# A change to a kernel

A Trainium2 kernel in raw Bass for eight cores. Each change is traced through the code before it is run; then its result is given, and at the end why.

## The inputs

From the reference program:

~~~python
D_MODEL = 1024
BATCH = 8
SEQ = 2048
DEPTH = 4
DEC_BATCH = 128
DEC_SEQ = 8
PAST_LEN = 16384
PAGE_SIZE = 128
POOL_WINDOWS = (2, 4, 8, 16)
N_POOL_GROUPS = len(POOL_WINDOWS)
POOL_GROUP_DIM = D_MODEL // 8
WIDTH_A = N_POOL_GROUPS * POOL_GROUP_DIM
POOL_BUF = max(POOL_WINDOWS) - 1
CHUNK = 128
N_SGU_HEADS = 8
SGU_HEAD_DIM = D_MODEL // N_SGU_HEADS
WIDTH_B = N_SGU_HEADS * SGU_HEAD_DIM
D_FF = 4 * D_MODEL
D_IN = WIDTH_A + 2 * WIDTH_B + 2 * D_MODEL
EPS = 1e-6
kernel_name = "pool_sgu_gated_hybrid_step"
def setup_inputs(seed: int = 0) -> dict:
    key = jax.random.key(seed)
    ks = jax.random.split(key, 24)
    f32 = jnp.float32
    def nrm(k, shape, scale):
        return jax.random.normal(k, shape, f32) * scale
    return {
        "x_prompt": nrm(ks[0], (BATCH, SEQ, D_MODEL), 1.0),
        "x_sample": nrm(ks[1], (DEC_BATCH, DEC_SEQ, D_MODEL), 1.0),
        "state_pool": nrm(ks[2], (DEPTH, DEC_BATCH, POOL_BUF, WIDTH_A), 1.0),
        "w_in": nrm(ks[3], (DEPTH, D_MODEL, D_IN), D_MODEL ** -0.5),
        "w_pool_grp": nrm(ks[4], (DEPTH, N_POOL_GROUPS, POOL_GROUP_DIM, POOL_GROUP_DIM), POOL_GROUP_DIM ** -0.5),
        "pool_scale": 1.0 + nrm(ks[5], (DEPTH, WIDTH_A), 0.1),
        "w_spatial": nrm(ks[6], (DEPTH, N_SGU_HEADS, CHUNK, CHUNK), 0.1),
        "b_spatial": 1.0 + nrm(ks[7], (DEPTH, N_SGU_HEADS, CHUNK), 0.1),
        "ln_v_g": 1.0 + nrm(ks[8], (DEPTH, WIDTH_B), 0.05),
        "ln_v_b": nrm(ks[9], (DEPTH, WIDTH_B), 0.02),
        "w_branch_a": nrm(ks[10], (DEPTH, WIDTH_A, D_MODEL), WIDTH_A ** -0.5),
        "w_branch_b": nrm(ks[11], (DEPTH, WIDTH_B, D_MODEL), WIDTH_B ** -0.5),
        "w_out": nrm(ks[12], (DEPTH, D_MODEL, D_MODEL), D_MODEL ** -0.5),
        "w_up": nrm(ks[13], (DEPTH, D_MODEL, D_FF), D_MODEL ** -0.5),
        "w_down": nrm(ks[14], (DEPTH, D_FF, D_MODEL), D_FF ** -0.5),
        "g_pre_mix": 1.0 + nrm(ks[15], (DEPTH, D_MODEL), 0.05),
        "g_post_mix": 1.0 + nrm(ks[16], (DEPTH, D_MODEL), 0.05),
        "g_pre_ffn": 1.0 + nrm(ks[17], (DEPTH, D_MODEL), 0.05),
        "g_post_ffn": 1.0 + nrm(ks[18], (DEPTH, D_MODEL), 0.05),
    }
~~~

## The kernel

This version passes the check below. Parts that the changes do not touch are left out, as marked.

~~~python
import numpy as np
from contextlib import ExitStack
import concourse.bass as bass
import concourse.mybir as mybir
from concourse.bass_utils import run_bass_kernel_spmd
F32 = mybir.dt.float32
BF16 = mybir.dt.bfloat16
AF = mybir.ActivationFunctionType
ALU = mybir.AluOpType
D = 1024
DEPTH = 4
NCORES = 8
SEQ = 2048
EPS = 1e-6
TMAX = 768
# ... lines 16 to 22 stand in the diff
ENGINES = ("pe", "act", "dve", "pool", "sp")
SL_A, SL_U, SL_V, SL_BA, SL_GA, SL_GB, SL_WO, SL_UP, SL_DN = 0, 1, 3, 5, 6, 8, 12, 14, 22
SL_US = 30
B11, B21, B12, B22 = 0, 2, 4, 6
# ... lines 27 to 33 stand in the diff
class Layer:
    def __init__(self, L):
        self.L, self.bi, self.l = L, L // DEPTH, L % DEPTH
        p0, npr, samp = BLOCKS[self.bi]
        self.npr, self.samp = npr, samp
        self.T = npr + (128 if samp else 0)
        self.NT = self.T // 128
        self.NP = self.NT // 2
        self.H = 128 * self.NP
        self.SBASE = 15 + npr
        self.first, self.last = L == 0, self.l == DEPTH - 1
# ... lines 45 to 51 stand in the diff
        self.mt = [list(range(self.M)), list(range(self.M, self.NT))]
        self.ffn = [(0, self.H), (self.H, self.T - self.H)]
        self.ft = [list(range(self.NP)), list(range(self.NP, self.NT))]
        used = [self.xs(i) for i in range(self.NT)] + ([self.xs(self.NT), SPK] if samp else [])
        self.free = [k for k in range(NX) if k not in used]
    def xs(self, i):
        return (6 * self.bi + i) % NX
    def late(self, i):
        return self.l == 0 and self.bi > 0 and i > 2
    def is_s(self, i):
        return self.samp and i == self.NT - 1
    def half(self, i):
# ... lines 64 to 77 stand in the diff
    return 0.17 + N / 1200.0
def dve_us(N, rate=1):
    return 0.15 + N / 960.0 / rate
SUMMED = {"C22": ["B12-B22"], "Y": ["B21-B11"], "X": ["B11+B22"], "C12": ["B12+B11"], "C21": ["B21+B22"]}
class Plan:
    def __init__(self):
        self.order = {e: [] for e in ENGINES}
        self.clk = {e: 0.0 for e in ENGINES}
# ... lines 86 to 88 left out
        self.free_at = {}
        self.there = {}
# ... lines 91 to 95 left out
    def put(self, e, us, ready, *step):
        end = max(self.clk[e], ready) + us
        self.clk[e] = end - (0.08 if e == "dve" else 0.0)
        self.order[e].append(step)
        self.when[step] = end + (0.26 if e == "pe" else 0.1)
        return self.when[step]
    def dma(self, e, us, lat, *step):
        self.clk[e] += 0.55 if e == "pool" else 0.05
        self.tdma = max(self.clk[e], self.tdma) + us
        self.order[e].append(step)
        return self.tdma + lat
# ... lines 107 to 128 left out
        while self.chains:
            self.advance(min(self.chains, key=lambda c: c[0]))
# ... lines 131 to 142 stand in the diff
        for s in slabs:
            while (L, s) not in self.there:
                self.load_next()
# ... lines 146 to 153 left out
        return [("htc", L, nk, i) for i in tiles]
# ... lines 155 to 206 left out
    def begin(self):
# ... lines 208 to 214 left out
        def first():
# ... lines 216 to 232 left out
        for what in ("cols", "invcnt", "bmask"):
# ... lines 234 to 248 left out
        for half in halves:
# ... lines 250 to 260 left out
        for half in halves:
# ... lines 262 to 275 left out
        for kind, c0, w in segs:
# ... lines 277 to 328 left out
    def up_group(self, y, j, n):
        N = y.ffn[n][1]
        self.need(y.L, SL_UP + j // 4)
        r = self.mm(mm_us(8, N), "up", y.L, j, n, after=self.normed("f", y.L, y.ft[n]))
        r = self.evac(r, N, "up", y.L, j, n)
# ... lines 334 to 344 stand in the diff
        after = {1: self.normed("f", L, y.ft[0]), 2: [("seedb", L, i)], 3: [("seede", L, i), ("tsum", L, 4)],
                 4: [("j22", L, i), ("tsum", L, 4)], 5: [("tsum", L, 1)], 6: [("seedb", L, i), ("tsum", L, 2)],
                 7: [("seede", L, i), ("tsum", L, 3)]}[k]
# ... lines 348 to 356 left out
    def st_relu(self, y, i):
        self.put("act", 0.19 + 2 * y.H * 0.000845, 0.0, "ur", y.L, i)
    def st_squares(self, y, s):
# ... lines 360 to 366 stand in the diff
        for jj in range(3):
            self.up_group(y, jj, 0)
# ... lines 369 to 372 left out
        for i, k in ((3, 1), (1, 2), (2, 2), (3, 2)):
            self.st(y, i, k)
# ... lines 375 to 380 stand in the diff
                self.need_norm("f", L, y.ft[1])
                for jj in range(3):
                    self.up_group(y, jj, 1)
# ... lines 384 to 407 left out
            if 3 < i < NQ - 1:
                self.st(y, i + 1, 1)
# ... lines 410 to 415 stand in the diff
                self.up_tile(y, s)
# ... lines 417 to 431 stand in the diff
        L = 0 if y is None else y.nxt
        if phase == 0:
            self.put("dve", dve_us(1024, 2), 0.0, "wmt", L)
# ... lines 435 to 440 left out
    def layer(self, y):
        L = y.L
# ... lines 443 to 504 left out
        for j in range(8):
# ... lines 506 to 529 left out
            if y.samp and j == 4:
                self.dma("sp", 1.5, 2.0, "svs", L)
# ... lines 532 to 537 stand in the diff
                self.branch_b(y, j, 1)
        for i in range(y.M, y.NT):
# ... lines 540 to 545 left out
    def up_plain(self, y):
        L = y.L
        self.need_norm("f", L, y.ft[0])
# ... lines 549 to 556 stand in the diff
            for jj in range(4):
                self.up_group(y, s8 * 4 + jj, 1)
            if y.nxt is not None:
# ... lines 560 to 567 stand in the diff
        if y.nxt is not None:
            self.dma("sp", 1.5, 2.0, "g", y.nxt, "pre_m")
        for s8 in range(4, 8):
# ... lines 571 to 578 stand in the diff
        for q in halves:
            self.need(y.L, SL_DN + o + q, SL_DN + a + q, SL_DN + b + q)
            self.put("dve", 2.28, 0.0, "wsum", y.L, what, o + q)
    def prod(self, y, name, p, w, parts=range(4)):
        for part in parts:
# ... lines 584 to 587 left out
            after = [{"C22": ("zcopy", y.L, p), "C11": ("yz", y.L, p), "C12": ("xc", y.L, p),
                      "C21": ("wseed", y.L, p)}.get(name)]
            after += [("wsum", y.L, summed, w + q) for summed in SUMMED.get(name, ())]
# ... lines 591 to 598 stand in the diff
            self.pace()
            self.pump()
            r = self.put("pe", mm_us(8, 512), 0.0, "std", y.L, half, part)
# ... lines 602 to 611 left out
    def down(self, y):
        L, NP = y.L, y.NP
# ... lines 614 to 629 left out
        for p in range(NP):
# ... lines 631 to 635 left out
            self.put("act", 0.8, r, "dsq", L, "C22", p)
            if p == 0:
# ... lines 638 to 657 stand in the diff
            r = self.put("dve", 0.69, r, "dog", L, "C11", p)
            self.put("act", 0.8, r, "dsq", L, "C11", p)
# ... lines 660 to 721 left out
    def tick(self, name, inc, *key):
        self.total[name] = self.total.get(name, 0) + inc
        self.table[key] = (name, self.total[name])
        return self.sem[name], inc
    def due(self, engine, *keys):
        out = []
        if not self.dry:
            for key in keys:
                name, value = self.table[key]
                if self.covered.get((engine, name), 0) < value:
                    self.covered[engine, name] = value
                    out.append((self.sem[name], value))
        return out
class Dry:
    def then_inc(self, sem, n):
        return self
# ... lines 738 to 741 left out
class Banks:
    def __init__(self):
        self.of, self.before = {}, {}
# ... lines 745 to 747 left out
    def take(self, freed_by, *key, at=None):
# ... lines 749 to 753 left out
            self.next = (b + 1) % 8
        before = self.tenant.get(b)
# ... lines 756 to 764 stand in the diff
    nc = bass.Bass("TRN2", target_bir_lowering=False, dynamic_dma_scratch_size=8192)
    def din(name, shape):
        return nc.dram_tensor(name, shape, F32, kind="ExternalInput").ap()
    def dout(name, shape):
        return nc.dram_tensor(name, shape, F32, kind="ExternalOutput").ap()
    xp = din("xp", [SEQ, D])
    xs = din("xs", [128, D])
    sp_in = din("sp", [DEPTH, 128, 960])
    wslab = din("wslab", [DEPTH, NSLAB, 128, 4096])
# ... lines 774 to 782 left out
    yp = dout("yp", [SEQ, D])
    ys = dout("ys", [128, D])
# ... lines 785 to 792 stand in the diff
    es = ExitStack()
    with es:
# ... lines 795 to 797 left out
        tick, due = C.tick, C.due
# ... lines 799 to 805 left out
        wslot = [sb(f"wslot{i}", [128, 4096], BF16) for i in range(NSLOT)]
# ... lines 807 to 813 left out
        nb = [sb(f"nb{i}", [128, 512], F32) for i in range(3)]
        hst = [sb(f"hst{i}", [128, 1024], BF16) for i in range(3)]
        sp5b = sb("sp5", [128, 768], F32)
# ... lines 817 to 837 left out
        class View:
            def __init__(self, y):
                T = y.T
# ... lines 841 to 854 left out
                self.P5 = R1[:, 0:8 * y.H].bitcast(BF16).rearrange("p (c t) -> p c t", c=16)
                f32 = R2[:, 0:32 * T].bitcast(F32).rearrange("p (c t) -> p c t", c=32)
                self.og22 = [f32[:, 16 + 4 * p:20 + 4 * p, 0:128] for p in range(y.NP)]
# ... lines 858 to 866 stand in the diff
        spare = R2[:, 32 * TS:32 * TS + 4096].bitcast(F32)
        bb32, vsamp = spare[:, 0:1024], spare[:, 1024:2048]
        gb32 = x[:, LAYERS[8].xs(5), :]
# ... lines 870 to 876 left out
        def og12(y, p):
            return q4(og0[:, 3 + p, :]) if y.last else q4(x[:, y.free[p], 0:512])
# ... lines 879 to 885 stand in the diff
        def up_weights(L, j, c):
            return quarters(L, SL_UP + j // 4)[c // 4, j % 4 // 2][:, c % 4, 128 * (j % 2):128 * (j % 2) + 128]
        def slab(L, s, kc):
# ... lines 889 to 906 stand in the diff
            return views[y.bi].stage[:, i - 3, :] if nk == "m" and y.late(i) else x[:, y.xs(i), :]
        def x_dram(y, i, sample, prompt):
            r0 = BLOCKS[y.bi][0] + 128 * i
            return sample if y.is_s(i) else prompt[r0:r0 + 128, :]
        def spent(L, s):
            y = LAYERS[L]
            if s >= SL_US:
                return [("mm", "st", L, 2 * (s - SL_US) - 1, 3)]
            if s == SL_A:
                return [("mm", "a", L, 1, 3)]
            if s < SL_V:
                return [("mm", "u", L, 1, 4 * (s - SL_U) + 3)]
            if s < SL_BA:
                return [("mm", "v", L, y.NT - (2 if y.early and s == SL_V else 1), s - SL_V)]
            if s == SL_BA:
                return [("mm", "ba", L, 7, 1)]
            if s < SL_GB:
                return [("mm", "ga", L, 4 * (s - SL_GA) + 3, 1)]
            if s < SL_WO:
                return [("mm", "bb" if (s - SL_GB) % 2 else "gb", L, 4 * ((s - SL_GB) // 2) + 3, 1)]
            if s < SL_UP:
                return [("mm", "out", L, y.NT - 1, 3)]
# ... lines 929 to 942 stand in the diff
                banks.before[key] = before
# ... lines 944 to 947 left out
            for kind, L, *k in plan["pe"]:
                y = LAYERS[L]
                V = views[y.bi]
# ... lines 951 to 1078 left out
                elif kind == "up":
# ... lines 1080 to 1088 left out
                    m.then_inc(*tick("matmuls", 1, "mm", "up", L, j, n))
                elif kind == "st":
                    i, prod = k
                    a11, a12, a22, sums, _, _ = quad(L, i)
                    (s, _) = y.quads[i]
                    h, T = V.hT, V.tsum
                    if prod == 1:
                        pacc = bank(("c11", L, i), "A", L, i, at=(at_a, at_f, at_e, at_a)[i] if i < 4 else at_a)
                        w, t, waits = a11, h[:, 0:4, V.lo], [dma_at(L, SL_UP + s)] + [("htc", L, "f", i) for i in y.ft[0]]
                    elif prod == 2:
                        pacc = ps[banks.of["A", L, i]]
# ... lines 1100 to 1115 stand in the diff
                    for v in due("pe", *waits):
                        pe.wait_ge(*v)
# ... lines 1118 to 1121 left out
                    m.then_inc(*tick("matmuls", 1, "mm", "st", L, i, prod))
# ... lines 1123 to 1145 left out
                elif kind == "cm":
# ... lines 1147 to 1154 left out
                    m.then_inc(*tick("matmuls", 1, "mm", "cm", L, h0))
# ... lines 1156 to 1158 left out
                        ptile = bank(("dog", L, "S", hf), "S", L, hf)
# ... lines 1160 to 1167 left out
                elif kind == "dn":
                    name, t, part = k
                    q, k0 = part // 2, 4 * (part % 2)
                    fT, lo, hi = V.fT, V.lo, V.hi
# ... lines 1172 to 1197 left out
                    at, src, wq, summed = {
# ... lines 1199 to 1214 left out
                    m.then_inc(*tick("matmuls", 1, "mm", "dn", L, name, t, part))
                    if name == "C21" and t == y.NP - 1 and part == 3:
                        banks.held.clear()
        def scalar_program(act):
# ... lines 1219 to 1229 left out
            for kind, L, *k in plan["act"]:
                y = LAYERS[L]
                V = views[y.bi]
# ... lines 1233 to 1295 left out
                elif kind == "up":
# ... lines 1297 to 1300 left out
                    copy_out(ps[banks.of["up", L, j, n]][:, 0:N], V.fT[:, j, n0:n0 + N], func=AF.Relu).then_inc(
                        *tick("scalar_out", 1, "ev", "up", L, j, n))
                elif kind == "seedb":
                    (i,) = k
                    before = banks.before["B", L, i]
                    for w in due("act", ("mm", "st", L, i, 1), *([before] if before else [])):
                        act.wait_ge(*w)
                    copy_out(ps[banks.of["A", L, i]][:, 0:y.H], ps[banks.of["B", L, i]][:, 0:y.H]).then_inc(
# ... lines 1309 to 1316 stand in the diff
                    (i,) = k
                    before = banks.before["E", L, i]
                    for w in due("act", ("mm", "st", L, i, 6), *([before] if before else [])):
                        act.wait_ge(*w)
                    copy_out(ps[banks.of["B", L, i]][:, 0:y.H], ps[banks.of["E", L, i]][:, 0:y.H]).then_inc(
                        *tick("scalar_out", 1, "seede", L, i))
                elif kind in ("c11", "c21"):
# ... lines 1324 to 1328 left out
                    copy_out(p[:, 0:y.H], V.fT[:, f, V.lo], func=AF.Relu).then_inc(*tick("scalar_out", 1, kind, L, i))
# ... lines 1330 to 1342 left out
                elif kind == "zcopy":
                    (t,) = k
                    for w in due("act", ("mm", "dn", L, "Z", t, 3), *[("mm", "tp", L, "f", i) for i in range(y.NT)]):
                        act.wait_ge(*w)
# ... lines 1347 to 1354 stand in the diff
                    (t,) = k
                    for w in due("act", ("xyz", L, t), ("dsq", L, "C11", t)):
# ... lines 1357 to 1359 left out
                elif kind == "dsq":
                    name, t = k
                    src, behind, i, ci = {
# ... lines 1363 to 1367 left out
                    square(ps[banks.of[src, L, t]][:, :], i, ci, "dsq", L, name, t).then_inc(*tick("scalar_out", 1, "dsq", L, name, t))
        def sg_read(w, L, j, n):
            return ("ev", "ba", L, j, n) if w == "ga" else ("gated", L, j, n)
        def vector_program(dve):
            def multiply(out, a, b):
                return dve.tensor_tensor(out=out, in0=a, in1=b, op=ALU.mult)
            def add(out, a, b, op=ALU.add):
                return dve.tensor_tensor(out=out, in0=a, in1=b, op=op)
            psc_by, fix_by = {}, {}
            for kind, L, *k in plan["dve"]:
                y = LAYERS[L]
                V = views[y.bi]
# ... lines 1380 to 1408 left out
                elif kind == "pool":
# ... lines 1410 to 1422 left out
                    if what == "sum" and s == 0:
# ... lines 1424 to 1426 left out
                        add(part(tmp[0], -14, wd + 14), ext(-14, wd + 14), ext(-15, wd + 14)).then_inc(
                            *tick("vector_out", 1, "sum", L, n, g, seg, 0))
                    elif what == "sum":
# ... lines 1430 to 1433 left out
                        add(part(oth, lo, wd - lo), part(cur, lo, wd - lo), part(cur, lo - sh, wd - lo)).then_inc(
# ... lines 1435 to 1441 left out
                    elif what == "diff":
# ... lines 1443 to 1448 left out
                        dve.scalar_tensor_tensor(out=out, in0=part(tmp[g % 2], 0, wd), scalar=1.0 / (2 << g), in1=ext(0, wd),
                                                 op0=ALU.mult, op1=ALU.subtract).then_inc(
                            *tick("vector_out", 1, "diff", L, n, g, seg))
                    else:
# ... lines 1453 to 1455 left out
                        add(V.dT[:, g, 0:15], t3x[:, 0:15], ext(0, 15), ALU.subtract).then_inc(
# ... lines 1457 to 1518 left out
                elif kind == "bb":
# ... lines 1520 to 1528 left out
                    add(m2, m2, p).then_inc(*tick("vector_out", 1, "ev", "bb", L, j, n))
# ... lines 1530 to 1536 left out
                elif kind == "xum":
# ... lines 1538 to 1541 left out
                    dve.scalar_tensor_tensor(out=xt, in0=V.og[:, i, :], scalar=stt[:, i, 3:4], in1=xt, op0=ALU.mult,
                                             op1=ALU.add).then_inc(*tick("vector_out", 1, "xum", L, i))
# ... lines 1544 to 1550 left out
                elif kind == "htc":
# ... lines 1552 to 1555 left out
                    dve.tensor_copy(out=V.hT[:, :, i * 128:(i + 1) * 128],
                                    in_=p.rearrange("p (c t) -> p c t", c=8)).then_inc(
                        *tick("vector_out", 1, "htc", L, nk, i))
                elif kind == "ssum":
# ... lines 1560 to 1579 stand in the diff
                    (i,) = k
                    f1, f2 = quad(L, i)[4:]
# ... lines 1582 to 1584 left out
                    add(V.fT[:, f, V.hi], p[:, 0:y.H], sp5[i % 2][:, 0:y.H]).then_inc(*tick("vector_out", 1, kind, L, i))
                elif kind == "up" and y.fast and k[0] > 3:
# ... lines 1587 to 1591 left out
                    multiply(f, f, f).then_inc(*tick("vector_out", 1, "up", L, j, n))
                elif kind == "up":
# ... lines 1594 to 1598 left out
                    multiply(f, f, f).then_inc(*tick("vector_out", 1, "up", L, j, n))
# ... lines 1600 to 1610 left out
                elif kind == "cm":
# ... lines 1612 to 1614 left out
                    add(Cm[:, h0:h0 + 4, :], q4(ps[banks.of["cm", L, h0]][:, :]), par(L)[2][h0 // 4]).then_inc(
                        *tick("vector_out", 1, "cm", L, h0))
                elif kind == "asum":
                    what, c = k
                    f, lo, hi = V.fT, V.lo, V.hi
# ... lines 1620 to 1643 left out
                    m.then_inc(*tick("vector_out", 1, "asum", L, what, c))
                elif kind == "wsum":
                    what, o = k
# ... lines 1647 to 1660 left out
                    add(slot(L, SL_DN + o)[:, :], slot(L, SL_DN + a + q)[:, :], slot(L, SL_DN + b + q)[:, :], op).then_inc(
                        *tick("vector_out", 1, "wsum", L, what, o))
                elif kind == "yz":
# ... lines 1664 to 1666 left out
                    add(hst32[t], ps[banks.of["Y", L, t]][:, :], hst32[t], ALU.subtract).then_inc(
                        *tick("vector_out", 1, "yz", L, t))
                elif kind == "c22c11":
# ... lines 1670 to 1672 left out
                    add(nb[t][:, :], nb[t][:, :], ps[banks.of["Y", L, t]][:, :], ALU.subtract).then_inc(
                        *tick("vector_out", 1, "c22c11", L, t))
                elif kind == "xyz":
# ... lines 1676 to 1679 left out
                    add(p, p, hst32[t]).then_inc(*tick("vector_out", 1, "xyz", L, t))
                elif kind == "xc":
# ... lines 1682 to 1685 left out
                    add(p, p, nb[t][:, :]).then_inc(*tick("vector_out", 1, "xc", L, t))
                elif kind == "dog":
                    name, t = k
                    src, behind, hf, out = {
# ... lines 1690 to 1695 left out
                        dve.wait_ge(*w)
                    if L and name in ("C22", "S"):
# ... lines 1698 to 1706 stand in the diff
                            dve.wait_ge(*w)
                    multiply(out, q4(ps[banks.of[src, L, t]][:, :]), q4(gpost[:, 512 * hf:512 * hf + 512])).then_inc(
                        *tick("vector_out", 1, "dog", L, name, t))
                elif kind == "xuf":
# ... lines 1711 to 1717 left out
                    for hf, (src, made) in enumerate(parts):
# ... lines 1719 to 1721 left out
                        dve.scalar_tensor_tensor(out=xt, in0=src, scalar=stt[:, i, 3:4], in1=xt, op0=ALU.mult,
                                                 op1=ALU.add).then_inc(
                            *tick("vector_out", 1, *(("xuf", L, i) if hf else ("xuf0", L, i))))
        def gpsimd_program(pool):
# ... lines 1726 to 1729 left out
            for kind, L, *k in plan["pool"]:
                y = LAYERS[L]
                if kind == "const":
                    (what,) = k
                    out = {"ident": ident16, "tril": trilT, "rep": rep16}[what]
                    pool.dma_start(out=out[:], in_=consts[what]).then_inc(*tick(what + "_in", 16, "const", what))
# ... lines 1736 to 1758 stand in the diff
                elif kind == "par":
                    raw16, lnb16, _ = par(L)
# ... lines 1761 to 1773 left out
                elif kind == "nrs":
# ... lines 1775 to 1777 left out
                    plus_eps(stt[:, i, 5:6], stt[:, i, 4:5]).then_inc(*tick("gpsimd_out", 1, "neps", L, nk, i))
                    for w in due("pool", ("neps", L, nk, i)):
                        pool.wait_ge(*w)
                    rsqrt(stt[:, i, 5:6]).then_inc(*tick("gpsimd_out", 1, "nrs", L, nk, i))
                elif kind == "vrs":
# ... lines 1783 to 1785 left out
                    plus_eps(vrs[:, i:i + 1], vmv[:, i, 1:2]).then_inc(*tick("gpsimd_out", 1, "veps", L, i))
                    for w in due("pool", ("veps", L, i)):
                        pool.wait_ge(*w)
                    rsqrt(vrs[:, i:i + 1]).then_inc(*tick("gpsimd_out", 1, "vrs", L, i))
                elif kind in ("mrs", "frs"):
                    (i,) = k
                    if kind == "mrs":
                        sums = [("osq", L, i, 0), ("osq", L, i, 1)]
                    elif i < y.NP:
                        sums = [("dsq", L, "C11", i), ("dsq", L, "C12", i)]
                    elif i < 2 * y.NP:
                        sums = [("dsq", L, "C21", i - y.NP), ("dsq", L, "C22", i - y.NP)]
                    else:
                        sums = [("dsq", L, "S", 0), ("dsq", L, "S", 1)]
                    for w in due("pool", *sums):
                        pool.wait_ge(*w)
                    plus_eps(stt[:, i, 2:3], stt[:, i, 0:1]).then_inc(*tick("gpsimd_out", 1, kind + "e", L, i))
                    for w in due("pool", (kind + "e", L, i)):
                        pool.wait_ge(*w)
                    pool.tensor_tensor(out=stt[:, i, 3:4], in0=stt[:, i, 1:2], in1=stt[:, i, 2:3], op=ALU.add).then_inc(
# ... lines 1806 to 1808 left out
                    rsqrt(stt[:, i, 3:4]).then_inc(*tick("gpsimd_out", 1, kind, L, i))
                elif kind == "svs":
# ... lines 1811 to 1819 left out
                    m.then_inc(*tick("gpsimd_out", 1, "svs", L, j))
        def sync_program(sp):
            def x_free(y, i):
                if y.bi == 0:
                    return []
                z = LAYERS[y.L - 1]
# ... lines 1826 to 1832 stand in the diff
                    (i,) = k
                    for w in due("sp", *x_free(y, i)):
# ... lines 1835 to 1853 stand in the diff
                        sp.wait_ge(*w)
                    sp.dma_start(out=views[y.bi].stage[:, i - 3, :], in_=x_dram(y, i, xs, xp)).then_inc(
                        *tick(f"late_in{i - 3}", 16, "xstage", L, i))
                elif kind == "g":
# ... lines 1858 to 1866 left out
                    out, sem = (gpre, "gpre_in") if what[:3] == "pre" else (gpost, "gpost_in")
                    sp.dma_start(out=out[:], in_=gammas[what][y.l:y.l + 1, :].broadcast_to([128, 1024])).then_inc(
                        *tick(sem, 16, "g", L, what))
                elif kind == "sconst":
                    (what,) = k
                    out = {"cols": colsb[:], "invcnt": invcnt[:].rearrange("p g w -> p (g w)"), "bmask": bmask[:]}[what]
                    sp.dma_start(out=out, in_=consts[what]).then_inc(*tick(what + "_in", 16, "sconst", what))
# ... lines 1874 to 1914 left out
                elif kind == "ystore":
# ... lines 1916 to 1918 left out
                    sp.dma_start(out=x_dram(y, i, ys, yp), in_=x[:, y.xs(i), :]).then_inc(
# ... lines 1920 to 1958 left out
        for half in range(2):
# ... lines 1960 to 1996 left out
        sp = state_pool[:, 16 * c:16 * (c + 1)].reshape(DEPTH, 16, 15, 4, 128)
# ... lines 1998 to 2010 left out
~~~

## The check

Each version is built for the chip and then run in the instruction-level simulator with its race detector on. The run must end, and the outputs must be finite and agree with the reference within bounds. A version can fail by a data race, a semaphore race, a deadlock, NaN or inf, wrong values, a read of memory that it has not written, or a refusal by the build. The simulator fills memory that was never written with NaN and refuses most reads of bytes that still belong to an earlier tile. The race detector takes semaphore waits and drains, with what follows from them, as order. Queue order serves between TensorE's matmuls and transposes, except in the row-tile case below; on another engine it does not order a compute instruction's write after an earlier compute instruction's read, whatever the distance. It also counts as data races, when nothing orders them, two engines on one PSUM bank and 32-partition quadrant, reads included; two matmuls from different row tiles of one tiling mode into one bank and quadrant; and two Pool instructions in which different Q7 cores both read or both write the same 16 partitions, the cores being counted from each operand's start partition. A wait on an engine's compute instruction covers its earlier compute instructions. Most reads of SBUF or PSUM bytes last written under another tensor's name are refused, padding included.

## Change 1, to the kernel above

~~~diff
--- before.py
+++ after.py
@@ -16,7 +16,7 @@
 BLOCKS = [(0, 768, False), (768, 768, False), (1536, 512, True)]
 NSLAB = 30
 NQ = 14
-NSUM = 10
+FAST_BLOCKS = (0, 1)
 NSLOT = 8
 AW = 896
 NX = 9
@@ -27,7 +27,9 @@
 MIX_ORDER = list(range(SL_UP))
 EARLY_ORDER = [SL_V, SL_A, SL_U, SL_U + 1, SL_V + 1] + list(range(SL_BA, SL_UP))
 FIRST_ORDER = [0, 1, 2, 3, 4, 6, 5] + list(range(7, SL_UP))
-UP_READING = [SL_UP] + [s + k for k in range(1, 8) for s in (SL_UP, SL_US)]
+UP_FIRST = [SL_US + 1, SL_UP + 1, SL_UP, SL_UP + 2, SL_UP + 3, SL_US + 2, SL_UP + 4, SL_UP + 5, SL_UP + 6, SL_US + 3,
+            SL_UP + 7, SL_US + 4]
+UP_SPENT = [SL_UP] + [s + k for k in range(1, 8) for s in (SL_US, SL_UP)]
 DN_ORDER = [SL_DN + q for q in (6, 7, 4, 5, 2, 3, 0, 1)]
 DN_FIRST = [SL_DN + q for q in (6, 7, 4, 5, 2, 0, 3, 1)]
 DN_LAST = [SL_DN + q for q in (0, 1, 6, 7, 4, 5, 2, 3)]
@@ -45,7 +47,7 @@
         self.nxt = L + 1 if L + 1 < DEPTH * len(BLOCKS) else None
         self.nsamp = self.nxt is not None and BLOCKS[self.nxt // DEPTH][2]
         self.early = samp and self.l > 0
-        self.fast = self.bi == 1
+        self.fast = self.bi in FAST_BLOCKS
         self.M = 3 if self.l == 0 else self.NP
         self.quads = [(k, j) for k in range(1, 8) for j in range(2)]
         self.mix = [(0, 128 * self.M), (128 * self.M, self.T - 128 * self.M)]
@@ -64,14 +66,18 @@
         return 0 if i < self.M else 1
 SPK = (6 * 2 + 6) % NX
 LAYERS = [Layer(L) for L in range(DEPTH * len(BLOCKS))]
-def layer_loads(L):
+def layer_slabs(L):
     y = LAYERS[L]
-    return ((FIRST_ORDER if y.first else EARLY_ORDER if y.early else MIX_ORDER)
-            + (UP_READING if y.fast else list(range(SL_UP, SL_DN))) + (DN_LAST if y.last else (DN_FIRST, DN_ORDER, DN_LAST)[y.bi]))
-LOADS = [(L, s) for L in range(len(LAYERS)) for s in layer_loads(L)]
+    mix = FIRST_ORDER if y.first else EARLY_ORDER if y.early else MIX_ORDER
+    dn = DN_LAST if y.last else (DN_FIRST, DN_ORDER, DN_LAST)[y.bi]
+    if not y.fast:
+        return [mix + list(range(SL_UP, SL_DN)) + dn] * 2
+    return [mix + UP_FIRST + [dn[0], SL_US + 5, dn[1], SL_US + 6, dn[2], SL_US + 7] + dn[3:], mix + UP_SPENT + dn]
+LOADS, SPENT = [[(L, s) for L in range(len(LAYERS)) for s in layer_slabs(L)[k]] for k in range(2)]
 LOAD_AT = {ls: n for n, ls in enumerate(LOADS)}
-def kept(L, s):
-    return LAYERS[L].fast and s in (SL_DN + B11, SL_DN + B11 + 1)
+SLOT_OF = {ls: n for n, ls in enumerate(LOADS[:NSLOT])}
+for n, ls in enumerate(LOADS[NSLOT:]):
+    SLOT_OF[ls] = SLOT_OF[SPENT[n]]
 def mm_us(n, N):
     return n * (N / 2400.0 + 0.0025)
 def act_us(N):
@@ -131,12 +137,13 @@
     def load_next(self):
         if self.loaded < len(LOADS):
             L, s = LOADS[self.loaded]
-            self.there[L, s] = self.dma("pool", 3.4 if s >= SL_US or kept(L, s) else 4.3 if LAYERS[L].fast and SL_UP < s < SL_DN else 5.7, 2.0, "slab", L, s)
+            self.there[L, s] = 0.0 if s >= SL_US else self.dma("pool", 5.7, 2.0, "slab", L, s)
             self.loaded += 1
     def pace(self):
         while self.loaded < len(LOADS) and self.clk["pool"] <= self.clk["pe"] + 6.0:
             n = self.loaded
-            if n >= NSLOT and self.free_at.get(LOADS[n - NSLOT], 1e9) > self.clk["pe"]:
+            made = LOADS[n][1] >= SL_US
+            if n >= NSLOT and not made and self.free_at.get(SPENT[n - NSLOT], 1e9) > self.clk["pe"]:
                 return
             self.load_next()
     def need(self, L, *slabs):
@@ -334,11 +341,10 @@
         if j % 4 == 3 and not y.fast:
             self.put("dve", dve_us(4 * N, 2), r, "up", y.L, j, n)
         self.pump(False)
-    def make_sums(self, y, k, half):
-        self.need(y.L, SL_UP + k)
-        for form in ((1, 3), (2, 4))[half]:
-            self.put("dve", 0.68, 0.0, "ssum", y.L, k, form)
-            self.dma("sp", 0.85, 2.0, "sstore", y.L, k, form)
+    def make_sums(self, y, k, forms):
+        self.need(y.L, SL_UP + k, SL_US + k)
+        for form in forms:
+            self.put("dve", 0.68, self.there[y.L, SL_UP + k], "ssum", y.L, k, form)
     def st(self, y, i, k):
         L, (s, j) = y.L, y.quads[i]
         self.need(L, SL_UP + s, *([SL_US + s] if k in (3, 5, 6, 7) else []))
@@ -360,7 +366,8 @@
         self.put("dve", dve_us(4 * y.T, 2), 0.0, "up", y.L, 4 * s + 3, 1)
     def down_sums(self, y, k):
         self.put("dve", dve_us(4 * y.H, 2), 0.0, "asum", y.L, "P5", k)
-        self.put("dve", dve_us(4 * y.H, 2), 0.0, "asum", y.L, "D2", k)
+        if y.NP == 2:
+            self.put("dve", dve_us(4 * y.H, 2), 0.0, "asum", y.L, "D2", k)
     def up_fast(self, y):
         L = y.L
         self.need_norm("f", L, y.ft[0])
@@ -375,6 +382,7 @@
         self.need_norm("f", L, range(2 * y.NP))
         for k in range(1, 5):
             self.put("dve", dve_us(4 * y.H, 2), 0.0, "tsum", L, k)
+        self.make_sums(y, 2, (1, 3, 2, 4))
         whole = 2 if y.samp else 0
         for i, (s, j) in enumerate(y.quads):
             if i == whole:
@@ -410,6 +418,8 @@
             self.st(y, i, 3)
             if j:
                 self.release(L, SL_US + s)
+            if 1 < s < 7:
+                self.make_sums(y, s + 1, (3, 4) if j else (1, 2))
             if 2 < i < NQ - 1:
                 self.st(y, i + 1, 5)
             if y.samp and j and s > 1:
@@ -417,15 +427,16 @@
             if i == whole + 1:
                 for n in range(2):
                     self.put("dve", dve_us(4 * y.ffn[n][1], 2), 0.0, "up", L, 3, n)
-            if j == 0 and i:
+            if j and s > 1:
                 self.st_squares(y, s - 1)
-            if j and s > 4:
-                self.down_sums(y, 4 * (s - 5))
+            if j == 0 and s > 5:
+                self.down_sums(y, 4 * (s - 6))
             if y.nxt is not None and i > 2 and i % 2 == 0:
                 self.prep(y, i // 2 - 2)
         self.st(y, NQ - 1, 4)
         self.release(L, SL_UP + 7)
         self.st_relu(y, NQ - 1)
+        self.down_sums(y, 8)
         self.st_squares(y, 7)
         self.down_sums(y, 12)
     def prep(self, y, phase):
@@ -532,6 +543,8 @@
         self.release(L, SL_BA, SL_GA + 1)
         for j in range(8):
             self.branch_b(y, j, 0)
+            if y.fast and j > 5:
+                self.make_sums(y, 1, (2, 4) if j > 6 else (1, 3))
         for i in range(y.M):
             self.out_proj(y, i)
             for j in (((0, 1), (2, 3), (4, 5, 6, 7)) if y.M == 3 else ((0, 1, 2), (3, 4, 5, 6, 7)))[i]:
@@ -549,8 +562,6 @@
         for s8 in range(4):
             for jj in range(4):
                 self.up_group(y, s8 * 4 + jj, 0)
-                if y.bi == 0 and s8 in (1, 2) and jj % 2:
-                    self.make_sums(y, s8, jj // 2)
         self.release(L, SL_WO, SL_WO + 1)
         self.need_norm("f", L, y.ft[1])
         for s8 in range(4):
@@ -560,8 +571,6 @@
                 self.prep(y, s8)
                 if s8 == 3:
                     self.prep(y, 4)
-            if y.bi == 0:
-                self.make_sums(y, 3 + s8 // 2, s8 % 2)
             self.release(L, SL_UP + s8)
         self.drain()
         self.dma("sp", 1.5, 2.0, "g", L, "post_f")
@@ -571,8 +580,6 @@
             for jj in range(4):
                 for n in range(2):
                     self.up_group(y, s8 * 4 + jj, n)
-                if y.bi == 0 and s8 < 7 and jj % 2:
-                    self.make_sums(y, s8 + 1, jj // 2)
             self.release(L, SL_UP + s8)
             self.down_sums(y, 4 * (s8 - 4))
     def wsum(self, y, o, a, b, what, halves=(0, 1)):
@@ -591,8 +598,8 @@
             r = self.put("pe", mm_us(4, 512), max(self.when.get(k, 0.0) for k in after), "dn", y.L, name, p, part)
         self.pump(False)
         return r
-    def asums(self, y, what):
-        for k in range(0, 16, 4):
+    def asums(self, y, what, chunks=range(0, 16, 4)):
+        for k in chunks:
             self.put("dve", dve_us(4 * y.H, 2), 0.0, "asum", y.L, what, k)
     def std_tile(self, y, half):
         for part in range(4):
@@ -638,20 +645,21 @@
                 self.asums(y, "D1")
         if NP == 3:
             self.wsum(y, B21, B21, B11, "B21-B11", (1,))
-            self.wsum(y, B22, B11, B22, "B11+B22")
+            self.asums(y, "D2")
+            self.wsum(y, B22, B11, B22, "B11+B22", (0,))
         if NP == 3:
             for part in range(3):
                 for p in range(NP):
                     self.prod(y, "Y", p, B21, (part,))
-        if y.bi == 0:
-            for q in range(2):
-                self.dma("sp", 3.4, 2.0, "keep", L, q)
         for p in range(NP):
             r = self.prod(y, "Y", p, B21, (3,) if NP == 3 else range(4))
             self.put("dve", 0.69, r, "yz", L, p)
             if p == 0 and NP == 2:
                 self.wsum(y, B12, B12, B22, "B12+B11")
-        self.asums(y, "G")
+        self.asums(y, "G", (0, 4))
+        if NP == 3:
+            self.wsum(y, B22, B11, B22, "B11+B22", (1,))
+        self.asums(y, "G", (8, 12))
         for p in range(NP):
             r = self.prod(y, "C11", p, B11)
             self.put("dve", 0.69, r, "c22c11", L, p)
@@ -756,9 +764,9 @@
         self.tenant[b] = freed_by
         self.of[key] = b
         return b, before
-SEMAPHORES = (["kept0", "kept1", "matmuls", "scalar_out", "vector_out", "gpsimd_out", "slab0b", "gpre_in", "gpost_in", "raw_in", "lnb_in", "late_in0", "late_in1", "late_in2",
+SEMAPHORES = (["matmuls", "scalar_out", "vector_out", "gpsimd_out", "slab0b", "gpre_in", "gpost_in", "raw_in", "lnb_in", "late_in0", "late_in1", "late_in2",
                "bsp0_in", "bsp1_in", "wpg_in", "state_in", "lng_rows", "lnb_rows", "spp_out", "sps_out", "svs_out"]
-              + [f"slab_in{k}" for k in range(NSLOT)] + [f"sums_out{k}" for k in range(NSUM)] + [f"x_in{k}" for k in range(NX)] + [f"y_out{k}" for k in range(NX)]
+              + [f"slab_in{k}" for k in range(NSLOT)] + [f"x_in{k}" for k in range(NX)] + [f"y_out{k}" for k in range(NX)]
               + [f"{c}_in" for c in ("ident", "tril", "rep", "cols", "invcnt", "bmask")])
 OUTPUTS = ["spp_out", "sps_out", "svs_out"] + [f"y_out{k}" for k in range(NX)]
 def build():
@@ -785,8 +793,6 @@
     spp = dout("spp", [DEPTH, 128, 60])
     sps = dout("sps", [DEPTH, 128, 960])
     svs = dout("svs", [DEPTH, 128, D])
-    b11_kept = nc.dram_tensor("b11_kept", [DEPTH, 2, 128, 4096], BF16, kind="Internal").ap()
-    up_sums = nc.dram_tensor("up_sums", [DEPTH, 8, 128, 4096], BF16, kind="Internal").ap()
     plan = Plan().make()
     hst_seq = [k[1:] for k in plan["act"] if k[0] == "nsq"]
     hst_before = {hst_seq[n]: hst_seq[n - 3] if n >= 3 else None for n in range(len(hst_seq))}
@@ -858,9 +864,6 @@
                 self.lo, self.hi = slice(0, y.H), slice(y.H, 2 * y.H)
                 f0, f1 = LAYERS[y.L + 1].free[0], LAYERS[y.L + 1].free[-1] + 1
                 free = x[:, f0:f1, :].rearrange("p a f -> p (a f)").bitcast(BF16)
-                half = [free[:, 1024 * u:1024 * u + 1024] for u in range(2 * len(LAYERS[y.L + 1].free))]
-                nb16 = [b[:, :].bitcast(BF16) for b in nb]
-                self.ssum = half[0::2] + nb16[0:1] + half[1::2] + [sp5b[:, 0:512].bitcast(BF16)] + nb16[1:3]
                 self.tsum = free[:, 0:16 * y.H].rearrange("p (k c t) -> p k c t", k=4, c=4)
         views = [View(LAYERS[DEPTH * b]) for b in range(len(BLOCKS))]
         TS = BLOCKS[2][1] + 128
@@ -879,7 +882,7 @@
         def ogs(y):
             return q4(og0[:, 5, :]) if y.last else q4(x[:, y.free[0], 512:1024])
         def slot(L, s):
-            return wslot[LOAD_AT[L, s] % NSLOT]
+            return wslot[SLOT_OF[L, s]]
         def quarters(L, s):
             w = slot(L, s)[:, :].rearrange("p (q c n) -> p q c n", q=4, c=4)
             return {(0, 0): w[:, 0], (1, 0): w[:, 1], (1, 1): w[:, 2], (0, 1): w[:, 3]}
@@ -889,18 +892,14 @@
             return slot(L, s)[:, :].rearrange("p (k n) -> p k n", k=kc)
         def dma_at(L, s):
             return ("slab", L, s)
+        def slab_sums(L, s):
+            return slot(L, SL_US + s)[:, :].rearrange("p (k c n) -> p k c n", k=4, c=4)
         def quad(L, i):
             (s, j) = LAYERS[L].quads[i]
-            w, sums = quarters(L, SL_UP + s), slot(L, SL_US + s)[:, :].rearrange("p (k c n) -> p k c n", k=4, c=4)
+            w, sums = quarters(L, SL_UP + s), slab_sums(L, s)
             n = slice(128 * j, 128 * j + 128)
             return (w[0, 0][:, :, n], w[1, 0][:, :, n], w[1, 1][:, :, n], [sums[:, k, :, n] for k in range(4)],
                     4 * s + j, 4 * s + 2 + j)
-        def sum_unit(s, form):
-            return 4 * (s - 1) + (1, 3, 2, 4).index(form)
-        def sums_stored(L, *units):
-            return [("sstore", L, *sum_at(max(n for n in range(28) if n % NSUM == u))) for u in units]
-        def sum_at(n):
-            return n // 4 + 1, (1, 3, 2, 4)[n % 4]
         def up_done(y):
             return [("mm", "st", y.L, NQ - 1, 4)] + ([("mm", "ut", y.L, 7)] if y.samp else []) if y.fast else [("mm", "up", y.L, 31, 1)]
         def norm_in(y, nk, i):
@@ -929,14 +928,13 @@
             if s < SL_DN:
                 k = s - SL_UP
                 if not y.fast:
-                    return [("mm", "up", L, 4 * k + 3, 1)] + ([("ssum", L, k, 4)] if k and y.bi == 0 else [])
+                    return [("mm", "up", L, 4 * k + 3, 1)]
                 return ([("mm", "st", L, 2 * k - 1, 4)] + ([("mm", "ut", L, k)] if y.samp else []) if k
                         else [("mm", "up", L, 3, 1)])
             w, q = (s - SL_DN) // 2 * 2, (s - SL_DN) % 2
             name = {B11: "C11", B22: "X", B12: "C12", B21: "C21"}[w]
             return ([("mm", "dn", L, name, y.NP - 1, 3)]
-                    + ([("wsum", L, "B21+B22", B21 + q)] if w == B22 else [])
-                    + ([("keep", L, q)] if w == B11 and y.bi == 0 else []))
+                    + ([("wsum", L, "B21+B22", B21 + q)] if w == B22 else []))
         def tensor_program(pe):
             def bank(freed_by, *key, at=None):
                 b, before = banks.take(freed_by, *key, at=at)
@@ -1100,16 +1098,16 @@
                         w, t, waits = a12, h[:, 4:8, V.lo], [("seedb", L, i)]
                     elif prod == 5:
                         pacc = bank(("sp5", L, i), "F", L, i, at=at_f)
-                        w, t, waits = sums[0], T[:, 0], [dma_at(L, SL_US + s), ("tsum", L, 1)]
+                        w, t, waits = sums[0], T[:, 0], [("ssum", L, s, 1), ("tsum", L, 1)]
                     elif prod == 6:
                         pacc = ps[banks.of["B", L, i]]
-                        w, t, waits = sums[1], T[:, 1], [("seedb", L, i), ("tsum", L, 2)]
+                        w, t, waits = sums[1], T[:, 1], [("ssum", L, s, 2), ("seedb", L, i), ("tsum", L, 2)]
                     elif prod == 7:
                         pacc = ps[banks.of["B", L, i]]
-                        w, t, waits = sums[2], T[:, 2], [("seede", L, i), ("tsum", L, 3)]
+                        w, t, waits = sums[2], T[:, 2], [("ssum", L, s, 3), ("seede", L, i), ("tsum", L, 3)]
                     elif prod == 3:
                         pacc = ps[banks.of["E", L, i]]
-                        w, t, waits = sums[3], h[:, 4:8, V.hi], [("seede", L, i)] + [("htc", L, "f", i) for i in range(2 * y.NP)]
+                        w, t, waits = sums[3], h[:, 4:8, V.hi], [("ssum", L, s, 4), ("seede", L, i)] + [("htc", L, "f", i) for i in range(2 * y.NP)]
                     else:
                         pacc = ps[banks.of["B", L, i]]
                         w, t, waits = a22, T[:, 3], [("j22", L, i), ("tsum", L, 4)]
@@ -1309,8 +1307,7 @@
                         *tick("scalar_out", 1, "seedb", L, i))
                 elif kind == "sp5":
                     (i,) = k
-                    for w in due("act", ("mm", "st", L, i, 5), *([("j12", L, i - 2)] if i > 1 else []),
-                                 *(sums_stored(L - 1, 7) if L == DEPTH and i == 0 else [])):
+                    for w in due("act", ("mm", "st", L, i, 5), *([("j12", L, i - 2)] if i > 1 else [])):
                         act.wait_ge(*w)
                     copy_out(ps[banks.of["F", L, i]][:, 0:y.H], sp5[i % 2][:, 0:y.H]).then_inc(*tick("scalar_out", 1, "sp5", L, i))
                 elif kind == "seede":
@@ -1347,8 +1344,7 @@
                     copy_out(ps[banks.of["Z", L, t]][:, :], hst32[t]).then_inc(*tick("scalar_out", 1, "zcopy", L, t))
                 elif kind == "c22copy":
                     (t,) = k
-                    for w in due("act", ("dog", L, "C22", t), ("xuf", L - 1, LAYERS[L - 1].NP + t) if L else ("cm", 0, 4),
-                                 *([] if y.bi else sums_stored(L, (3, 8, 9)[t]))):
+                    for w in due("act", ("dog", L, "C22", t), ("xuf", L - 1, LAYERS[L - 1].NP + t) if L else ("cm", 0, 4)):
                         act.wait_ge(*w)
                     copy_out(ps[banks.of["Z", L, t]][:, :], nb[t][:, :]).then_inc(*tick("scalar_out", 1, "c22copy", L, t))
                 elif kind == "wseed":
@@ -1560,20 +1556,23 @@
                     s, form = k
                     w = quarters(L, SL_UP + s)
                     a11, a12, a21, a22 = w[0, 0], w[1, 0], w[0, 1], w[1, 1]
-                    n = sum_unit(s, form)
-                    u = [V.ssum[sum_unit(s, f) % NSUM].rearrange("p (c n) -> p c n", c=4) for f in range(1, 5)]
-                    for v in due("dve", dma_at(L, SL_UP + s), *([("sstore", L, *sum_at(n - NSUM))] if n >= NSUM else []),
+                    u = slab_sums(L, s)
+                    for v in due("dve", dma_at(L, SL_UP + s), *spent(*SPENT[LOAD_AT[L, SL_US + s] - NSLOT]),
                                  *([("ssum", L, s, form // 2)] if form in (2, 4) else [])):
                         dve.wait_ge(*v)
-                    a, b, op = ((a21, a22, ALU.add), (u[0], a11, ALU.subtract), (a11, a21, ALU.subtract),
-                                (a12, u[1], ALU.subtract))[form - 1]
-                    add(u[form - 1], a, b, op).then_inc(*tick("vector_out", 1, "ssum", L, s, form))
+                    a, b, op = ((a21, a22, ALU.add), (u[:, 0], a11, ALU.subtract), (a11, a21, ALU.subtract),
+                                (a12, u[:, 1], ALU.subtract))[form - 1]
+                    add(u[:, form - 1], a, b, op).then_inc(*tick("vector_out", 1, "ssum", L, s, form))
                 elif kind == "tsum":
                     (n,) = k
                     h, T = V.hT, V.tsum
                     b11, b12, b21, b22 = h[:, 0:4, V.lo], h[:, 0:4, V.hi], h[:, 4:8, V.lo], h[:, 4:8, V.hi]
                     for w in due("dve", *[("htc", L, "f", i) for i in range(2 * y.NP)], *([("tsum", L, n - 1 if n < 4 else 2)] if n in (2, 4) else [])):
                         dve.wait_ge(*w)
+                    if y.l == 0 and y.bi:
+                        z = LAYERS[L - 1]
+                        for w in due("dve", *[("ystore", L - 1, i) for i in range(z.NT) if z.xs(i) in y.free]):
+                            dve.wait_ge(*w)
                     a, b = ((b12, b11), (b22, T[:, 0]), (b22, b12), (b21, T[:, 1]))[n - 1]
                     add(T[:, n - 1], a, b, ALU.subtract).then_inc(*tick("vector_out", 1, "tsum", L, n))
                 elif kind in ("j22", "j12"):
@@ -1698,9 +1697,6 @@
                         z = LAYERS[L - 1]
                         for w in due("dve", ("xuf", L - 1, z.NP + t if name == "C22" else z.NT - 1)):
                             dve.wait_ge(*w)
-                    if y.bi == 0 and name == "C22":
-                        for w in due("dve", *sums_stored(L, t)):
-                            dve.wait_ge(*w)
                     if y.l == 0 and y.bi and name in ("C22", "S"):
                         z = LAYERS[L - 1]
                         for w in due("dve", *[("ystore", L - 1, i) for i in range(z.NT) if z.xs(i) in y.free]):
@@ -1736,23 +1732,14 @@
                 elif kind == "slab":
                     (s,) = k
                     n = LOAD_AT[L, s]
-                    for w in due("pool", *(spent(*LOADS[n - NSLOT]) if n >= NSLOT else [])):
+                    for w in due("pool", *(spent(*SPENT[n - NSLOT]) if n >= NSLOT else [])):
                         pool.wait_ge(*w)
-                    out, src = wslot[n % NSLOT][:, :], up_sums[y.l, s - SL_US] if s >= SL_US else wslab[y.l, s]
-                    if kept(L, s):
-                        src = b11_kept[y.l, s - SL_DN - B11]
-                        for w in due("pool", ("keep", y.l, s - SL_DN - B11)):
-                            pool.wait_ge(*w)
-                    if s >= SL_US:
-                        for w in due("pool", *[("sstore", y.l, s - SL_US, form) for form in range(1, 5)]):
-                            pool.wait_ge(*w)
+                    out, src = slot(L, s)[:, :], wslab[y.l, s]
                     if n == 0:
                         for w in due("pool", ("xload", 0, 3)):
                             pool.wait_ge(*w)
                         out, src = [a.rearrange("p (k n) -> p k n", k=8)[:, :, 0:256] for a in (out, src)]
-                    if y.fast and SL_UP < s < SL_DN:
-                        out, src = out[:, 0:3072], src[:, 0:3072]
-                    pool.dma_start(out=out, in_=src).then_inc(*tick(f"slab_in{n % NSLOT}", 16, "slab", L, s))
+                    pool.dma_start(out=out, in_=src).then_inc(*tick(f"slab_in{SLOT_OF[L, s]}", 16, "slab", L, s))
                 elif kind == "slab0b":
                     out, src = [a.rearrange("p (k n) -> p k n", k=8)[:, :, 256:512] for a in (wslot[0][:, :], wslab[0, 0])]
                     pool.dma_start(out=out, in_=src).then_inc(*tick("slab0b", 16, "slab0b"))
@@ -1826,7 +1813,7 @@
                 there = [t for t in range(z.NT) if z.xs(t) == y.xs(i)]
                 return ([("ystore", z.L, t) for t in there] if there
                         else [("xuf", z.L - 1, z.NP + p) for p in range(z.NP)]
-                              + (up_done(z) if z.bi else sums_stored(z.L, i, 4 + i)))
+                              + up_done(z))
             for kind, L, *k in plan["sp"]:
                 y = LAYERS[L]
                 if kind == "xload":
@@ -1835,19 +1822,6 @@
                         sp.wait_ge(*w)
                     sp.dma_start(out=x[:, y.xs(i), :], in_=x_dram(y, i, xs, xp)).then_inc(
                         *tick(f"x_in{y.xs(i)}", 16, "xload", y.bi, i))
-                elif kind == "sstore":
-                    s, form = k
-                    for w in due("sp", ("ssum", L, s, form)):
-                        sp.wait_ge(*w)
-                    u = sum_unit(s, form) % NSUM
-                    sp.dma_start(out=up_sums[y.l, s, :, 1024 * form - 1024:1024 * form], in_=views[y.bi].ssum[u]).then_inc(
-                        *tick(f"sums_out{u}", 16, "sstore", L, s, form))
-                elif kind == "keep":
-                    (q,) = k
-                    for w in due("sp", dma_at(L, SL_DN + B11 + q)):
-                        sp.wait_ge(*w)
-                    sp.dma_start(out=b11_kept[y.l, q], in_=slot(L, SL_DN + B11 + q)[:, :]).then_inc(
-                        *tick(f"kept{q}", 16, "keep", L, q))
                 elif kind == "xstage":
                     (i,) = k
                     for w in due("sp", ("mm", "dn", L - 1, "C12", LAYERS[L - 1].NP - 1, 3)):
~~~

### Trace

1. Hunks in order.
 - Constants: `NSUM` goes; `FAST_BLOCKS = (0, 1)`, `UP_FIRST`, `UP_SPENT` come.
 - `self.fast` now also covers block 0.
 - `layer_slabs` gives a load order and a spent order; `SLOT_OF` replaces `n % NSLOT`.
 - `load_next`/`pace`: an SL_US slab has no DMA.
 - `make_sums`: DVE writes into the weight slot, no store; new call sites in `layer` and `up_fast`.
 - `down_sums`, `st_squares`: D2 moves to `down` for NP 3; squares and P5 shift.
 - `up_plain` loses its sums.
 - `down`: `B11+B22` splits round the G sums; "keep" goes.
 - Semaphores kept*, sums_out* and DRAM `up_sums`, `b11_kept` go.
 - `spent`, PE st waits, ACT waits, `ssum`, `tsum`, slab DMA, `x_free`, sync kinds are altered.

2. Slot map. A fast layer loads 14 + 12 + 6 + 5 = 37 slabs; the spent list has 14 + 15 + 8 = 37. Is every `SPENT[n]` already in `SLOT_OF` when load n+8 asks? Layer 0 loads: 14 US1, 15 UP1, 16 UP0, 17 UP2, 18 UP3, 19 US2, 20 to 22 UP4 to UP6, 23 US3, 24 UP7, 25 US4, 26 dn0, 27 US5, 28 dn1, 29 US6, 30 dn2, 31 US7, then dn3 to dn7. They replace: US1 takes slab 5 (slab 6 in `MIX_ORDER` layers), UP1 takes 7, UP0 8, UP2 9, UP3 10, US2 11, UP4 12, UP5 13, UP6 UP0, US3 US1, UP7 UP1, US4 US2, dn0 UP2, US5 US3, dn1 UP3, US6 US4, dn2 UP4, US7 US5, dn3 UP5, dn4 US6, dn5 UP6, dn6 US7, dn7 UP7. Each named tenant was loaded earlier, so no KeyError.

3. Can a sum overwrite a live tenant? `ssum` waits `spent(*SPENT[LOAD_AT[L, SL_US + s] - NSLOT])`. US1: ("ba",7,1) or ("ga",3,1). US2: ("bb",7,1). US3: st(1,3); US4: st(3,3); US5: st(5,3); US6: st(7,3); US7: st(9,3). The replaced slab's DMA landed before PE read it, so the chain DMA, PE, DVE holds, and the old sums' DVE writes precede the PE reads. Covered.

4. Does PE read finished sums? Prod 5, 6, 7 and 3 wait `("ssum", L, s, 1)`, 2, 3 and 4. Emission: s=1 at `branch_b` j=6,7, order 1,3,2,4; s=2 after tsum, order 1,3,2,4; s=3 at i=2 (forms 1,2) and i=3 (3,4); s=7 at i=10 and 11. Form 2 waits form 1 and form 4 waits form 2 by `form // 2`. Arithmetic: u0=a21+a22, u1=u0-a11, u2=a11-a21, u3=a12-u1, as before. All four 1024-column pieces are written.

5. Is a21 in SBUF? The 3072-column cut is removed, so columns 3072 to 4095 arrive. UP slab s is spent at st(2s-1,4); DVE's read of it precedes ssum 4, which PE's st(2s-2,3) waits for, so the next DMA is behind that read.

6. Deadlock? `need` pushes loads in order onto Pool. For s=1, load 15 waits ("ga",7,1), already placed, since `release(L, SL_BA, SL_GA + 1)` stands before `branch_b`. At i=2, US3 forces loads 20 to 22: out-projection and ("up",3,1), the DVE halves of which come by i=1. At i=4, UP7 waits st(1,4); i=6, dn0 waits st(3,4); i=10, dn2 waits st(7,4). The prod-4 lines are left out, but `self.st(y, NQ - 1, 4)` after the loop means a lag of one. No forward wait shows.

7. Semaphores. `slab_in{SLOT_OF[L, s]}` ticks 16 per DMA into that slot. A second DMA into a slot issues only after the first was consumed, so two are not in flight on one semaphore, the danger the Trainium skill's DMA page describes. The removed names have no printed user left.

8. `tsum` in block 0 writes x[6:9]: 16*384 = 6144 bf16, exactly three 1024-word fp32 rows. Earlier readers include xuf of layer L-1, before `htc(L,"f")` on DVE, which tsum waits for. In layer 4 rows 3 to 5 still await stores of block 0; the added `("ystore", L - 1, i)` waits cover them. Block 1 then loads rows 6 to 8: `x_free` now uses `up_done(z)` = st(13,4), after every PE read of tsum.

9. Removed waits in `c22copy`, `dog` C22 and `sp5` guarded only DMA reads of sum units in nb, sp5b and x. Those stores are gone, so nothing is left to guard.

10. Squares and P5. `st_squares(s-1)` runs at j=1, s=2..7. P5 chunk 0 (with chunks 16 to 19, squares of s=4, at i=9) is emitted at i=10; chunk 4 needs s=5, squared at i=11, emitted at i=12; chunk 8 needs s=6, squared at i=13, emitted after the loop; chunk 12 follows `st_squares(y, 7)`. In order.

11. D2 for NP 3 now comes after D1 on DVE. Does D1 consume D2, or overwrite its inputs? The asum body is left out. By the weight sums this is Strassen's scheme, with left sums such as A12-A22; a D2 formed there shares no result with a D1 that writes elsewhere, and it still precedes G. Nothing printed contradicts that, but it is not proved.

12. `B11+B22` half 1 now sits between G 4 and G 8. It reads B11 half 1, whose slot frees on C11 part 3 alone, now that "keep" is dropped. If C11 takes G, as its place suggests, part 3 waits for G 12, a later DVE step, which covers the wsum. X names `("wsum", ..., w + q)` for both halves. The NP 3 `B12+B11` step is in unprinted lines after Y, so it plausibly still follows.

13. Operands: ssum is a bf16 SBUF `tensor_tensor` on partitions 0 to 127 throughout, both inputs in quadrant 0, legal for VectorE. SBUF does not grow.

14. Weighing: no certain fault was met. The riskiest new access is the DVE write of sums into a weight slot, closed by `*spent(*SPENT[LOAD_AT[L, SL_US + s] - NSLOT])` together with the PE ssum waits. What remains open is the D2/D1 order in unprinted asum lines. The forecast is that the version passes, with wrong values or a data race as the residual risk.

Verdict before the run: it passes the check (chance of passing: 72 in 100).

### Result

The version failed with a data race.

~~~text
RaceCondition: Single-core race (core 0)
WRITE(wslot5) without proper synchronization with prior op READ(wslot5) which is DVE instruction #1281, but this WRITE is only synchronized with DVE instructions through #1278. The current op is SDMA packets on SWDGE queue 0 (qPoolDynamic) engines 0,1,2,3,4,5,6,7,8,9,10,11,12,13,14,15 (#140 on engine 0).
Prior Instruction I-32801 : DVE TensorTensor out=[dt.bfloat16@wslot2_set:[[4096, 128], [1, 4096]]] in=[dt.bfloat16@wslot5_set:[[4096, 128], [1, 4096]], dt.bfloat16@wslot2_set:[[4096, 128], [1, 4096]]] op=AluOpType.add  update:S[s_vector_out]++1
Current Instruction I-38635 :  PL DMACopy out=[dt.bfloat16@wslot5_set:[[4096, 128], [1, 4096]]] in=[dt.float32@wslab_set+524288:[[4096, 128], [1, 4096]]] queue=qPoolDynamic mode=Copy oob_is_err=True cce_op=AluOpType.bypass single_packet=False ant_dge_precooked=False  update:S[s_slab_in5]+=16
~~~

## Trying a fix

The DMA writing `wslot5` reads `wslab` at 524288 = 128*4096, slab 1 of the first weight layer. The earlier access, DVE #1281, adds `wslot5` into `wslot2` over 4096 columns: likely `B11+B22` half 1 of layer 3, where `DN_LAST` loads B11 first. `spent` frees B11 on C11 part 3 alone. The change put half 1 behind `self.asums(y, "G", (0, 4))`. Counting back, 1280 and 1279 are the G sums and 1278 is the last `yz`, which is what C11 waits for. Step 12 supposed that C11 takes G; the message speaks against it. The slab DMA must wait for the wsum itself. Naming it in `spent` keeps the split and mends the last layer of both three-tile blocks; moving the wsum back would undo it.

~~~diff
--- before.py
+++ after.py
@@ -935,5 +935,6 @@
             name = {B11: "C11", B22: "X", B12: "C12", B21: "C21"}[w]
             return ([("mm", "dn", L, name, y.NP - 1, 3)]
-                    + ([("wsum", L, "B21+B22", B21 + q)] if w == B22 else []))
+                    + ([("wsum", L, "B21+B22", B21 + q)] if w == B22 else [])
+                    + ([("wsum", L, "B11+B22", B22 + q)] if w == B11 else []))
         def tensor_program(pe):
             def bank(freed_by, *key, at=None):
~~~

The Pool DMA into a B11 slot now waits for the DVE sum that reads the same half, so the reported pair is ordered. The wsum needs only earlier down slabs, PE products and DVE steps, so no cycle shows. For two-tile layers the key rests on a left-out line, though `SUMMED` names that sum for X. The first race may hide another in the moved D2 sums or in the shared slots; that is the main doubt. Chance of passing: 80 in 100.

The patched version passed the check.

The pass confirms the missing order and the two-tile key, which rested on a left-out line; the patched version was not run on a chip. It cures the fault and keeps the split sum. A wait on a later DVE step that covers the sum would have served too, so the load need not wait for the wsum itself. It gives up only a load's overlap with that sum; where C11 already covers the sum, the wait adds no order. That C11 waits for the last yz is a guess at left-out PE waits, though the `after` map supports it. No printed place calls for the same mend.

## Why change 1 failed

The rule comes from the check: a slot whose readers are PE and DVE instructions, as here, may be refilled only behind semaphore waits or drains, with what follows from them, that cover every reader of its old tenant. In the passing kernel both halves of the sum preceded Y, hence yz, so the wait on C11 covered them. A chip has no such order either, and the Trainium skill's overview page calls unsynchronized access a real hazard; whether the load would land early enough to do damage was not run.

The trace in hindsight. Step 12 went wrong. It reached the exact place, "whose slot frees on C11 part 3 alone", then closed it with "If C11 takes G, as its place suggests". Nothing printed says that C11 takes G. The printed `after` map gives `"C11": ("yz", y.L, p)`, and `down` issues yz before `self.asums(y, "G", (0, 4))`. `SUMMED` names B11 as an input of the X sum, while `spent` listed an extra reader for B22 only.

Step 3 tested the new tenants for SL_US sums but not the next layer's loads over the DN slabs. Step 7's "A second DMA into a slot issues only after the first was consumed" was not ensured for B11 half 1. Step 9's "nothing is left to guard" holds for the removed stores. Step 11's D2/D1 question is no fault shown: the patched version keeps that order and passed. Step 14 carried only D2/D1 as open and let the assumption of step 12 count as closed.

To carry over. When a change moves a reader of a buffer later on its engine, list every reader of the slot's old tenant and check that the reuse wait reaches an instruction at or after the moved one, using the waits of the releasing product, and leave the point open where those waits are not printed.
